# A change to a kernel

A Trainium2 kernel in raw Bass. Each change is traced through the code before it is run; then its result is given, and at the end why.

## The inputs

From the reference program:

~~~python
D_MODEL = 1024
BATCH = 1
SEQ = 256
DEPTH = 2
N_MEM = 256
D_FF = 2816
EPS = 1e-6
GLA_HEADS = 4
GLA_DK = D_MODEL // 2 // GLA_HEADS
GLA_DV = D_MODEL // GLA_HEADS
GLA_GATE_RANK = 16
GLA_GATE_TAU = 16.0
GLA_CHUNK = 64
MLA_HEADS = 8
MLA_Q_RANK = 384
MLA_KV_RANK = 256
MLA_NOPE = 128
MLA_ROPE = 64
MLA_DV = 128
ROPE_BASE = 10000.0
Q_BLOCK = 128
MEM_HEADS = 4
MEM_DH = 128
MEM_Q_WIDTH = MEM_HEADS * MEM_DH
MIX_WIDTH = D_MODEL + MEM_Q_WIDTH
GLA_WIDTHS = (GLA_HEADS * GLA_DK, GLA_HEADS * GLA_DK, GLA_HEADS * GLA_DV,
              GLA_GATE_RANK, GLA_HEADS * GLA_DV, MEM_Q_WIDTH)
GLA_IN = sum(GLA_WIDTHS)
GLA_SPLITS = tuple(int(c) for c in np.cumsum(GLA_WIDTHS)[:-1])
MLA_WIDTHS = (MLA_Q_RANK, MLA_KV_RANK, MLA_ROPE, MEM_Q_WIDTH)
MLA_IN = sum(MLA_WIDTHS)
MLA_SPLITS = tuple(int(c) for c in np.cumsum(MLA_WIDTHS)[:-1])
N_GLA = (DEPTH + 1) // 2
N_MLA = DEPTH // 2
RET_HEADS = 4
RET_QK_DIM = 128
RET_V_DIM = 256
MLSTM_HEADS = 4
MLSTM_QK_DIM = 128
def setup_inputs(seed=0):
    out = dict(first_inputs(seed))
    for name, value in second_inputs(seed + 1).items():
        if name != "x":
            out[name + "_2"] = value
    return out
def setup_inputs(seed=0):
    import zlib
    import numpy as np
    out = dict(_drawn_inputs(seed))
    spreads = {}
    factors = {'ffn1_norm': 3.849,
     'ffn2_norm': 5.106,
     'mix_norm': 2.693,
     'mem_norm': 8.0,
     'memq_norm': 8.0,
     'memk_norm': 8.0,
     'gla_b_alpha': 2.801,
     'gla_out_norm': 5.767,
     'mla_q_norm': 8.0,
     'mla_kv_norm': 8.0,
     'mla_qn_norm': 8.0,
     'mla_qr_norm': 8.0,
     'mla_kn_norm': 8.0,
     'mla_kr_norm': 8.0,
     'b_merge_2': 8.0,
     'conv_b_2': 8.0,
     'ret_norm_g_2': 26.29,
     'mlstm_norm_g_2': 190.991}
    for name, (base, spread) in spreads.items():
        noise = np.random.default_rng([zlib.crc32(name.encode()), seed]).standard_normal(out[name].shape)
        drawn = base * np.exp(spread * noise) if base else spread * noise
        out[name] = __import__('jax').numpy.asarray(drawn.astype(out[name].dtype))
    for name, factor in factors.items():
        out[name] = (out[name] * factor).astype(out[name].dtype)
    return out
~~~

## The kernel

This version passes the check below. Parts that the changes do not touch are left out, as marked.

~~~python
from contextlib import ExitStack
import numpy as np
import concourse.bass as bass
from concourse import mybir
F32 = mybir.dt.float32
F32R = mybir.dt.float32r
BF16 = mybir.dt.bfloat16
U32 = mybir.dt.uint32
ACT = mybir.ActivationFunctionType
ALU = mybir.AluOpType
AX_X = mybir.AxisListType.X
P = 128
T = 256
D = 1024
DT = D // P
FF = 2816
FPAIRS = FF // 256
SLOT = 2048
RING = 3
WARM = 12
PIECES = 4
# ... lines 22 to 26 left out
GLA_TAU = 16.0
LAYERS = 2
DEEP_ALPHA = (2 * LAYERS) ** 0.25
NEG = -3.0e38
FFN_SLOTS = 3 * FPAIRS
# ... lines 32 to 47 left out
B2_IN, B2_RET, B2_ML, B2_OUT, B2_FFN = (
# ... lines 49 to 51 left out
FFN_END = {3: B2, 4: B2 + LAYER2_SLOTS, 5: B2 + 2 * LAYER2_SLOTS}
# ... lines 53 to 78 left out
    at = {name: i + 1 for i, name in enumerate(names)}
    return lambda name, n=0: n * len(names) + at[name]
def build(nc, d_slots, d_x, d_mem, d_params, d_params2, d_consts, d_lngb, d_out):
    with ExitStack() as ctx:
        def sb(name, shape, dt=F32):
            return ctx.enter_context(nc.sbuf_tensor(name, shape, dt))
        def sem(name):
            return ctx.enter_context(nc.semaphore(name))
        raw = sb("raw", [P, RING, SLOT])
        whi = sb("whi", [P, RING, SLOT], F32R)
        wlo = sb("wlo", [P, RING, SLOT], F32R)
        x = sb("x", [P, DT, T])
        sb("pad_in", [P, 8])
        in_hi = sb("in_hi", [P, 12, T], F32R)
        in_lo = sb("in_lo", [P, 12, T], F32R)
        sb("pad_params", [P, 8])
        params = sb("params", [P, NPARAM])
        params2 = sb("params2", [P, LAYERS * NPARAM2])
        consts = sb("consts", [P, NCONST])
# ... lines 98 to 103 stand in the diff
        eps = sb("eps", [P, 2])
        ps = ctx.enter_context(nc.psum_tensor("ps", [P, 8, 512], F32))
        def const(name):
            o, w = CONSTS[name]
# ... lines 108 to 114 left out
        def view(o, *shape):
            n = int(np.prod(shape))
            v = ws[:, o:o + n]
            if len(shape) == 2:
                v = v.rearrange("p (a b) -> p a b", b=shape[1])
            elif len(shape) == 3:
                v = v.rearrange("p (a b c) -> p a b c", b=shape[1], c=shape[2])
            return v
# ... lines 123 to 131 left out
        def bcast(ap, n):
            return ap.unsqueeze(1).to_broadcast([ap.shape[0], n, ap.shape[1]])
        def flat(v):
            return v.rearrange("p a b -> p (a b)")
        ones, ones_half, ident = const("ones"), const("ones_half"), const("ident")
# ... lines 137 to 139 left out
        raw_full = [sem(f"raw_full{j}") for j in range(RING)]
        hi_ready, lo_ready, slot_used = sem("hi_ready"), sem("lo_ready"), sem("slot_used")
# ... lines 142 to 147 left out
        piece_full = [[sem(f"piece{c}_{i}") for i in range(PIECES - 1)] + [raw_full[c]] for c in range(3)]
# ... lines 149 to 168 left out
        hn_stats, hn_var, hn_log, hn_r = sem("hn_stats"), sem("hn_var"), sem("hn_log"), sem("hn_r")
        hn_shift, hn_done, hn_turned = sem("hn_shift"), sem("hn_done"), sem("hn_turned")
        mix_dve, acc_bank = sem("mix_dve"), sem("acc_bank")
# ... lines 172 to 177 stand in the diff
        h_turned, ln_log = sem("h_turned"), sem("ln_log")
        m_stored, m_loaded = sem("m_stored"), sem("m_loaded")
        gb_loaded = [sem("gb1_loaded"), sem("gb2_loaded")]
# ... lines 181 to 185 left out
        def act_hi(act, c, r=0):
            j = c % RING
            act.wait_ge(raw_full[j], 16 * (c // RING + 1) + 16 * r)
            if c >= RING or not isinstance(r, int):
                act.wait_ge(slot_used, c - 2 + 3 * r)
            act.activation(whi[:, j], raw[:, j], ACT.Copy).then_inc(hi_ready, 1)
        def dve_lo(dve, c, r=0):
            j = c % RING
            dve.wait_ge(hi_ready, c + 1 + 3 * r)
            dve.tensor_tensor(wlo[:, j], raw[:, j], whi[:, j].bitcast(F32), ALU.subtract).then_inc(lo_ready, 1)
        def dve_narrow_lo(dve, c, n, at, r=0):
            j = c % RING
            hi, full = (v[:, j].rearrange("p (k w) -> p k w", w=256) for v in (whi, raw))
            dve.wait_ge(hi_ready, c + 1 + 3 * r)
            dve.tensor_tensor(hi[:, :, at:at + n], full[:, :, 0:n], hi[:, :, 0:n].bitcast(F32), ALU.subtract).then_inc(lo_ready, 1)
# ... lines 201 to 205 left out
        def act_piece_hi(act, c, i):
            act.wait_ge(piece_full[c][i], 16)
            w = slice(i * PIECE, (i + 1) * PIECE)
            act.activation(whi[:, c, w], raw[:, c, w], ACT.Copy).then_inc(hi_ready if i == PIECES - 1 else piece_hi, 1)
        def dve_piece_lo(dve, c, i):
            if i == PIECES - 1:
                dve.wait_ge(hi_ready, c + 1)
# ... lines 213 to 215 left out
            dve.tensor_tensor(wlo[:, c, w], raw[:, c, w], whi[:, c, w].bitcast(F32), ALU.subtract)\
                .then_inc(lo_ready if i == PIECES - 1 else piece_lo, 1)
        def pe_piece(pe, c, k):
            i, part = divmod(k, DT // PIECES)
            if part == 0:
                if i == PIECES - 1:
                    pe.wait_ge(lo_ready, c + 1)
                else:
                    pe.wait_ge(piece_lo, (PIECES - 1) * c + i + 1)
        def pe_weight(pe, out, j, o, hi, lo, start, stop, n=P):
# ... lines 226 to 228 left out
        def pe_pair(pe, out, j, at=range(DT)):
            for m in range(2):
                for k in range(DT):
                    last = pe_weight(pe, out[:, m * T:(m + 1) * T], j, k * 256 + m * P, in_hi[:, at[k]], in_lo[:, at[k]],
                                     k == 0, k == DT - 1)
            return last
# ... lines 235 to 278 left out
        def pe_acc_slot(pe, j, hi, lo, first=False):
# ... lines 280 to 284 left out
        def act_split(act, src, hi):
            act.activation(hi, src, ACT.Copy).then_inc(split_hi, 1)
        def dve_split(dve, n, src, hi, lo):
            dve.wait_ge(split_hi, n + 1)
            dve.tensor_tensor(lo, src, hi.bitcast(F32), ALU.subtract).then_inc(split_lo, 1)
# ... lines 290 to 292 left out
        def act_rms_factor(act, n, sums, factor, dim, exact=False):
# ... lines 294 to 309 left out
        SQUARE_STEPS = 7
        def pool_squares(pool, n, ready, src, sq, step, done):
            first = n * (SQUARE_STEPS - 1)
# ... lines 313 to 327 left out
        h_hi = sb("h_hi", [P, 2, T], F32R)
        h_lo = sb("h_lo", [P, 2, T], F32R)
        LASTF = FPAIRS - 1
        last_hi, last_lo = in_hi[:, 8:10], in_lo[:, 8:10]
        def is_first(f):
            return isinstance(f, int) and f == 0
        def ffn_banks(f):
            up0, sums = (3, 6) if is_first(f) else (6, 3)
            return banks(up0, 1, 512), banks(sums, 1, T)
        def pair(v):
            return v.rearrange("p (a b) -> p a b", a=2)
        def pe_ffn(pe, f, c, r3, parts=None, between=None):
            fb = f * FPAIRS
            up0_ps, ffn_sums = ffn_banks(f)
            def gate(i, s, i3, out):
                pe.wait_ge(lo_ready, c + s + 1 + 3 * r3 + 3 * i3)
                pe.wait_ge(ffn_silu, fb + i)
                pe_pair(pe, out, (c + s) % RING).then_inc(slot_used, 1)
            def up(i, s, i3, out):
                pe.wait_ge(lo_ready, c + s + 1 + 3 * r3 + 3 * i3)
                pe.wait_ge(ffn_mul, fb + i)
                pe_pair(pe, out, (c + s) % RING).then_inc(slot_used, 1)
            def down(i, s, i3, hi, lo, first=False):
                pe.wait_ge(lo_ready, c + s + 1 + 3 * r3 + 3 * i3)
                pe.wait_ge(ffn_hl, fb + i + 1)
                pe_acc_slot(pe, (c + s) % RING, lambda kk: hi[:, kk], lambda kk: lo[:, kk], first).then_inc(slot_used, 1)
# ... lines 354 to 359 left out
            else:
                hi_part, lo_part = parts or (lambda k: pe.wait_ge(fin_hi, DT * f + k + 1),
                                             lambda k: pe.wait_ge(fin_lo, DT * f + k + 1))
                pe.wait_ge(lo_ready, c + 2 + 3 * r3)
# ... lines 364 to 386 left out
            pe.wait_ge(lo_ready, c + FFN_SLOTS + 3 * r3)
            pe.wait_ge(ffn_hl, fb + FPAIRS)
            pe_acc_last(pe, (c + FFN_SLOTS - 1) % RING, lambda kk: last_hi[:, kk], lambda kk: last_lo[:, kk])
        x_tok = x[:, :, :].rearrange("p a b -> p (a b)").rearrange("p (t h n) -> p t h n", t=2, h=2)
# ... lines 391 to 394 left out
        def act_first_hi(act, c, u):
            j = c % RING
            act.wait_ge(raw_full[j], 16 * (c // RING + 1))
            act.activation(first_hi(u), raw[:, j], ACT.Copy).then_inc(hi_ready, 1)
        def dve_first_lo(dve, c, u):
            j = c % RING
            dve.wait_ge(hi_ready, c + 1)
            dve.tensor_tensor(first_lo(u), raw[:, j], first_hi(u).bitcast(F32), ALU.subtract).then_inc(lo_ready, 1)
        def turn_bank(m, t, h):
            return ps[:, 4 + h if m % 2 else 2 * t + h, :]
        def pe_turn_y(pe, m, t):
            for h in range(2):
                pe.wait_ge(y_done, 4 * m + 2 * t + h + 1)
                for k in range(4):
                    last = pe.transpose(turn_bank(m, t, h)[:, k * P:(k + 1) * P], x_tok[:, t, h, k * P:(k + 1) * P], ident)
                last.then_inc(y_turned, 1)
        def act_tok_hi(act, m, t):
            for h in range(2):
                act.wait_ge(y_turned, 4 * m + 2 * t + h + 1)
                src = turn_bank(m, t, h).rearrange("p (a b) -> p a b", a=4)
                act.activation(in_hi[:, 4 * h:4 * h + 4, t * P:(t + 1) * P], src, ACT.Copy).then_inc(tok_hi, 1)
        def dve_tok_lo(dve, m, t):
            for h in range(2):
# ... lines 418 to 420 left out
                dve.tensor_tensor(in_lo[:, k, a], src, in_hi[:, k, a].bitcast(F32), ALU.subtract).then_inc(tok_lo, 1)
        def pe_tok_half(pe, out, w_hi, w_lo, t, pause=None, then=None):
# ... lines 423 to 434 left out
        def pe_first_pair(pe, outs, m, c, half):
            for t in range(2):
                a, o = slice(t * P, (t + 1) * P), outs[t]
                for g in range(2):
                    w_hi, w_lo = first_hi(g), first_lo(g)
                    if t == 0:
                        pe.wait_ge(lo_ready, c + g + 1)
                    pe.wait_ge(tok_hi, 4 * m + 2 * t + g + 1)
                    for kk in range(4):
                        k, w = 4 * g + kk, slice(kk * 512, kk * 512 + 512)
                        pe.matmul(o, in_hi[:, k, a], w_hi[:, w], start=(k == 0), stop=False, skip_group_check=True)
                        pe.matmul(o, in_hi[:, k, a], w_lo[:, w], start=False, stop=False, skip_group_check=True)
                    if t == 0 and g == 1:
                        pe_turn_y(pe, m, 1)
                    pe.wait_ge(tok_lo, 4 * m + 2 * t + g + 1)
                    for kk in range(4):
                        k, w = 4 * g + kk, slice(kk * 512, kk * 512 + 512)
                        last = pe.matmul(o, in_lo[:, k, a], w_hi[:, w], start=False, stop=(k == DT - 1), skip_group_check=True)
                    if t == 1:
# ... lines 454 to 463 stand in the diff
            return last
        def pe_ffn_tok(pe, f, c, m_in, m_out):
            fb = f * FPAIRS
            up0_ps, ffn_sums = ffn_banks(f)
            def gate(i, s, i3):
                pe.wait_ge(lo_ready, c + s + 1 + 3 * i3)
                pe.wait_ge(ffn_silu, fb + i)
                pe_pair(pe, gate_ps, (c + s) % RING).then_inc(slot_used, 1)
            def up(i, s, i3):
                pe.wait_ge(lo_ready, c + s + 1 + 3 * i3)
                pe.wait_ge(ffn_mul, fb + i)
                pe_pair(pe, up_ps, (c + s) % RING).then_inc(slot_used, 1)
            def down(i, s, i3, first=False):
                pe.wait_ge(lo_ready, c + s + 1 + 3 * i3)
# ... lines 478 to 482 left out
            if m_in is None:
                pe.wait_ge(lo_ready, c + 2)
# ... lines 485 to 498 left out
            else:
# ... lines 500 to 506 left out
                last.then_inc(h_turned, 1)
# ... lines 508 to 515 left out
            s9, s10 = c + FFN_SLOTS - 2, c + FFN_SLOTS - 1
            pe.wait_ge(lo_ready, s9 + 1)
            pe.wait_ge(ffn_hl, fb + LASTF)
            for h in range(2):
                pe_down_part(pe, s9 % RING, h_hi, h_lo, 0, h)
            pe.wait_ge(lo_ready, s10 + 1)
            pe.wait_ge(ffn_hl, fb + LASTF + 1)
            for h in range(2):
                pe_down_part(pe, s10 % RING, last_hi, last_lo, 0, h).then_inc(down_half, 1)
            for h in range(2):
                last = pe_down_part(pe, s9 % RING, h_hi, h_lo, 1, h)
            last.then_inc(slot_used, 1)
            pe_down_part(pe, s10 % RING, last_hi, last_lo, 1, 0).then_inc(down_half, 1)
            if m_out is not None:
                pe_turn_y(pe, m_out, 0)
            pe_down_part(pe, s10 % RING, last_hi, last_lo, 1, 1).then_inc(slot_used, 1)
        def wait_down(dve, f, t, h):
            if t == 1 and h == 1:
# ... lines 534 to 539 stand in the diff
            for k in range(DT):
                tiles(act, k)
                act_ffn_in_tile(act, gain, k)
        def dve_ffn_in(dve, f, gain, k):
            dve.wait_ge(fin_hi, DT * f + k + 1)
            dve.scalar_tensor_tensor(in_lo[:, k], x[:, k], par(gain, k), in_hi[:, k].bitcast(F32), ALU.mult, ALU.subtract)\
# ... lines 546 to 559 left out
        def act_ffn(act, f, c, r3, normed, after_first=None, then=None):
            fb = f * FPAIRS
            def silu(i, gate_slots, src):
# ... lines 563 to 569 left out
                act.activation(out, src, ACT.Silu).then_inc(ffn_silu, 1)
            def hidden_hi(i, used, hi):
                act.wait_ge(ffn_mul, fb + i + 1)
                if used is not None:
                    act.wait_ge(slot_used, used + c + 3 * r3)
                act.activation(flat(hi), hidden, ACT.Copy).then_inc(ffn_hh, 1)
# ... lines 576 to 582 left out
            if normed:
                act_log_exp(act)
                act.wait_ge(fin_sums, f + 1)
                act.activation(stat[:, :], ffn_banks(f)[1], ACT.Ln, scale=1.0 / D, bias=eps[:, 0:1]).then_inc(fin_log, 1)
                act.wait_ge(fin_log, f + 1)
                act.activation(stat[:, :], stat[:, :], ACT.Exp, scale=-0.5).then_inc(fin_factor, 1)
# ... lines 589 to 595 left out
            else:
                act.wait_ge(h_turned, f - 3)
                act.activation(flat(h_hi), ps[:, 3, :], ACT.Copy).then_inc(ffn_hh, 1)
# ... lines 599 to 623 left out
        def dve_ffn(dve, f, c, r3, normed, before_last=None, then=None):
            fb = f * FPAIRS
            def gate(i, gate_slots, src):
                if normed:
                    dve.wait_ge(slot_used, gate_slots + c + 3 * r3)
                    dve.wait_ge(ffn_silu, fb + i)
                    dve.tensor_tensor(pair(gate_n), pair(src), bcast(stat[:, :], 2), ALU.mult).then_inc(ffn_gate, 1)
                    dve.wait_ge(ffn_silu, fb + i + 1)
                    dve.tensor_tensor(pair(silu_t), pair(silu_t), bcast(stat[:, :], 2), ALU.mult).then_inc(ffn_scaled, 1)
            def mul(i, up_slots, src=up_ps):
                dve.wait_ge(slot_used, up_slots + c + 3 * r3)
                if normed:
                    dve.wait_ge(ffn_scaled, fb + i + 1)
                else:
                    dve.wait_ge(ffn_silu, fb + i + 1)
                dve.wait_ge(ffn_hl, fb + i)
                if len(src.shape) == 2:
                    dve.tensor_tensor(hidden, silu_t, src, ALU.mult).then_inc(ffn_mul, 1)
                else:
                    dve.tensor_tensor(pair(hidden), pair(silu_t), src, ALU.mult).then_inc(ffn_mul, 1)
            def hidden_lo(i, hi, lo):
                dve.wait_ge(ffn_hh, fb + i + 1)
                src = ps[:, 3, :] if isinstance(i, int) and i == 0 and not normed else hidden
                dve.tensor_tensor(flat(lo), src, flat(hi).bitcast(F32), ALU.subtract).then_inc(ffn_hl, 1)
# ... lines 648 to 680 left out
        def dve_add(dve, i, slots, scale, then=None):
# ... lines 682 to 790 left out
        def pe_head_norm(pe, n, sq, sums=head_sums, mat=None, squares=None):
# ... lines 792 to 842 left out
        def act_mem(act, c, n, e):
            def evict(s):
                if s == 2:
                    act.wait_ge(wide_half, W_MEM[n] + 1)
                else:
                    act.wait_ge(slot_used, c + s + 1)
                src = ps[:, 4 + (e + s) % 3, :]
                if s < 2:
                    act.activation(flat(mem_k[:, 2 * s:2 * s + 2]), src, ACT.Copy).then_inc(evicted, 1)
                else:
                    act.activation(mem_v[:, s - 2], src, ACT.Copy).then_inc(evicted, 1)
# ... lines 854 to 1030 left out
        def act_gla(act):
            c = L0_IN
            def used(s):
# ... lines 1034 to 1073 left out
            act.activation(g_decay, chunks(g_b)[:, :, GLA_C - 1:GLA_C].rearrange("p g c -> p (g c)"), ACT.Exp,
                           scale=1.0 / GLA_TAU).then_inc(gla_act, 1)
# ... lines 1076 to 1231 left out
        m_in = view(0, 10, T)
# ... lines 1233 to 1269 left out
        def pe_mla(pe):
# ... lines 1271 to 1290 left out
            def chunk(i):
# ... lines 1292 to 1297 left out
                if i in TOK:
                    places = KV_AT if i < 2 else CQ_AT
                    for t in range(2):
                        o, a = out[:, t * 512:(t + 1) * 512], slice(t * P, (t + 1) * P)
                        for k, at in enumerate(places):
                            first = k * 1024 + 512 * i if i < 2 else k * 512
# ... lines 1304 to 1322 left out
            def sums(i):
# ... lines 1324 to 1521 left out
        def dve_mla(dve):
# ... lines 1523 to 1543 left out
            def scale(n):
# ... lines 1545 to 1596 left out
            dve.tensor_tensor(m_qr, m_qr, bcast(const("cos_m"), 4), ALU.mult).then_inc(mla_dve, 1)
            dve.wait_ge(mla_dve, MD("qr_c"))
            dve.tensor_tensor(m_qr, m_qr, m_qr_t, ALU.add).then_inc(mla_dve, 1)
# ... lines 1600 to 1630 left out
        def pe_values2(pe, v, sums=None):
# ... lines 1632 to 1661 left out
        def act_head_r(act, n):
# ... lines 1663 to 1665 left out
            act.activation(hn_scale[:, :], hn_scale[:, :], ACT.Exp, scale=-0.5).then_inc(hn_r, 1)
# ... lines 1667 to 1676 left out
        def act_head_norm(act, n, out):
            act.wait_ge(hn_shift, 2 * n + 2)
            for t in range(2):
                for h in range(HEADS):
                    g = 4 * t + h
                    last = act.activation(out[:, t, h * 256:(h + 1) * 256], head_out(t, h), ACT.Identity,
                                          scale=hn_scale[:, g:g + 1], bias=hn_bias[:, g:g + 1])
# ... lines 1684 to 1692 left out
        def act_head_hi(act, n, gain, k0, m, at):
            act.wait_ge(hn_turned, 2 * n + 1 + k0 // 4)
            for k in range(k0, k0 + m):
                last = act.activation(in_hi[:, at + k - k0], head_turned(n, k), ACT.Copy, scale=gain(k))
            last.then_inc(split_hi, 1)
        def dve_head_lo(dve, n, sp, gain, k0, m, at):
            dve.wait_ge(split_hi, sp + 1)
            for k in range(k0, k0 + m):
                last = dve.scalar_tensor_tensor(in_lo[:, at + k - k0], head_turned(n, k), gain(k),
                                                in_hi[:, at + k - k0].bitcast(F32), ALU.mult, ALU.subtract)
            last.then_inc(split_lo, 1)
        LN_SUMS = 12
        ln_parts6 = sb("ln_parts6", [P, 2, 24])
        ln_mv = sb("ln_mv", [P, 2, 2])
        ln_r = sb("ln_r", [P, 2])
# ... lines 1708 to 1715 stand in the diff
            q, r = 4 * l + 2 * which + t, ln_r[:, t:t + 1]
            act.wait_ge(ln_mean, q + 1)
            act.activation(r, ln_mv[:, t, 1:2], ACT.Ln, bias=eps[:, 1:2]).then_inc(ln_log, 1)
            act.wait_ge(ln_log, q + 1)
            act.activation(r, r, ACT.Exp, scale=-0.5).then_inc(ln_rstd, 1)
        def dve_ln_tok(dve, l, which, t, stats, parts):
# ... lines 1722 to 1727 left out
            for h in range(2):
                v = x_tok[:, t, h]
                dve.scalar_tensor_tensor(v, v, ln_mv[:, t, 0:1], g[:, h], ALU.subtract, ALU.mult).then_inc(ln_centred, 1)
            dve.wait_ge(ln_rstd, q + 1)
            for h in range(2):
                v = x_tok[:, t, h]
                dve.wait_ge(ln_centred, 2 * q + h + 1)
                dve.scalar_tensor_tensor(v, v, ln_r[:, t:t + 1], b[:, h], ALU.mult, ALU.add).then_inc(y_done, 1)
# ... lines 1736 to 1754 left out
        def dve_entry(dve, t, h):
            wait_down(dve, 3, t, h)
            dve.wait_ge(x_tok_set, 1)
            v = x_tok[:, t, h]
# ... lines 1759 to 1765 stand in the diff
            sp = SPLIT_B2 + l * SPLITS2
            def run(a, b):
                for s in range(a, b):
                    pe.wait_ge(lo_ready, B2 + s + 1 + 3 * r3)
                    pe.wait_ge(evicted, E_B2 + pair2(s) - 2 + er)
                    pe_pair(pe, bank2(s), (B2 + s) % RING).then_inc(slot_used, 1)
            def wide(a, g):
                pe.wait_ge(lo_ready, B2 + a + g + 1 + 3 * r3)
# ... lines 1774 to 1776 left out
            pe_first_pair(pe, (bank2(S_RV0), bank2(S_RV0 + 1)), 2 * l, B2 + 3 * r3, True)
            run(S_RQK, S_GATES)
            pe.wait_ge(lo_ready, B2 + S_GATES + 1 + 3 * r3)
# ... lines 1780 to 1819 left out
            def proj(c, bank, at, ready):
                for i in range(4):
                    pe.wait_ge(lo_ready, c + i + 1 + 3 * r3)
# ... lines 1823 to 1845 left out
            pe.wait_ge(lo_ready, c + 1)
            for k in range(DT):
                ready(k)
                w = slice(k * 256, k * 256 + 256)
                for t in range(2):
                    o, a = ps[:, 0, t * 256:(t + 1) * 256], slice(t * P, (t + 1) * P)
                    pe.matmul(o, in_hi[:, k, a], whi[:, c % RING, w], start=(k == 0 and t == 0), stop=False,
                              skip_group_check=True)
                    pe.matmul(o, in_hi[:, k, a], wlo[:, c % RING, w], start=False, stop=False, skip_group_check=True)
                    last = pe.matmul(o, in_lo[:, k, a], whi[:, c % RING, w], start=False, stop=False, skip_group_check=True)
            last.then_inc(slot_used, 1)
            def out_tile(i, t, pause=None, then=None):
                pe.wait_ge(lo_ready, c + i + 1)
                j = (c + i) % RING
                return pe_tok_half(pe, ps[:, out_bank(i, t), :], whi[:, j], wlo[:, j], t, pause, then)
            out_tile(1, 0)
            out_tile(1, 1).then_inc(slot_used, 1)
            out_tile(2, 0).then_inc(out_half, 1)
            out_tile(3, 0).then_inc(out_half, 1)
# ... lines 1865 to 1871 stand in the diff
            def ret_gain(k):
                return par2(l, "ret_g", k)
            def ml_gain(k):
                return par2(l, "ml_g", k)
            def used(s):
# ... lines 1877 to 1879 left out
            def copy(s, out, func=ACT.Copy):
                hi(s)
                used(s)
                src = bank2(s) if len(out.shape) == 2 else pair(bank2(s))
                act.activation(out, src, func).then_inc(evicted, 1)
            def copy_turned(s):
                hi(s)
                used(s)
# ... lines 1888 to 1890 left out
                act.activation(r_swap[64:128, p], pair(bank2(s))[0:64], ACT.Copy).then_inc(evicted, 1)
# ... lines 1892 to 1924 left out
            act.activation(rows[0:4, ROW_B], ps[64:68, 7, 0:T], ACT.Copy).then_inc(ml_act, 1)
            act.activation(rows[0:4, ROW_M], ps[96:100, 7, 0:T], ACT.Copy).then_inc(ml_act, 1)
# ... lines 1927 to 1929 left out
            act.activation(rows[0:4, ROW_E], rows[0:4, ROW_E], ACT.Exp, scale=-1.0).then_inc(ml_act, 1)
# ... lines 1931 to 1940 left out
            act.activation(small[:, 48:64], ps[:, 7, 256:272], ACT.Copy).then_inc(ml_act, 1)
# ... lines 1942 to 1960 left out
            act.activation(scores2, scores2, ACT.Exp, scale=-1.0).then_inc(ml_act, 1)
# ... lines 1962 to 2008 left out
            act_first_hi(act, B2_FFN + 3 * r3, 0)
            act_first_hi(act, B2_FFN + 1 + 3 * r3, 1)
            act_log_exp(act)
            act_ln_rstd(act, l, 0, 0)
            act_tok_hi(act, 2 * l + 1, 0)
# ... lines 2014 to 2020 stand in the diff
                act_ln_rstd(act, l, 1, 1)
        def layer2_dve(dve, l):
            r3 = l * (LAYER2_SLOTS // RING)
# ... lines 2024 to 2028 left out
            def turn(p):
                v, w = r_qk[:, 2 * p:2 * p + 2], r_swap[:, 2 * p:2 * p + 2]
                dve.wait_ge(evicted, E_B2 + pair2(S_RQK) + p + 1 + er)
                dve.tensor_tensor(v, v, bcast(const("cos_r"), 2), ALU.mult).then_inc(ret_dve, 1)
                dve.tensor_tensor(w, w, bcast(const("sin_r"), 2), ALU.mult).then_inc(ret_dve, 1)
                dve.wait_ge(ret_dve, TD(f"sin{p}", l))
                dve.tensor_tensor(v, v, w, ALU.add).then_inc(ret_dve, 1)
# ... lines 2036 to 2072 left out
            dve.tensor_tensor(rows[0:4, ROW_I], rows[0:4, ROW_I], rows[0:4, ROW_B], ALU.add).then_inc(ml_dve, 1)
            dve.tensor_tensor(rows[0:4, ROW_F], rows[0:4, ROW_F], rows[0:4, ROW_M], ALU.add).then_inc(ml_dve, 1)
# ... lines 2075 to 2078 left out
            dve.tensor_tensor_scan(rows[0:4, ROW_B], ones_row, rows[0:4, ROW_F], 0.0,
                                   ALU.mult, ALU.add).then_inc(ml_dve, 1)
            dve.wait_ge(ml_dve, LD("b", l))
            dve.tensor_tensor(rows[0:4, ROW_A], rows[0:4, ROW_I], rows[0:4, ROW_B], ALU.subtract).then_inc(ml_dve, 1)
# ... lines 2083 to 2152 left out
            def ret_out(i):
# ... lines 2154 to 2156 left out
                dve.tensor_tensor(v, v, pair(ps[:, i, :]), ALU.mult).then_inc(mix_dve, 1)
            def mix(i):
# ... lines 2159 to 2161 left out
                dve.tensor_tensor(w, w, pair(ps[:, 4 + i, :]), ALU.mult).then_inc(mix_dve, 1)
                dve.wait_ge(mix_dve, XD(f"ml{i}", l))
                dve.tensor_tensor(v, v, w, ALU.add).then_inc(mix_dve, 1)
# ... lines 2165 to 2202 left out
            dve_first_lo(dve, B2_FFN + 3 * r3, 0)
            out(1, 0)
            out(1, 1)
            dve_first_lo(dve, B2_FFN + 1 + 3 * r3, 1)
            out(2, 0)
            out(3, 0)
            dve_ln_tok(dve, l, 0, 0, 6, 4)
            out(2, 1)
            dve_tok_lo(dve, 2 * l + 1, 0)
# ... lines 2212 to 2218 stand in the diff
            if l < LAYERS - 1:
                dve_first_lo(dve, FFN_END[l + 4] + 1, 1)
            else:
# ... lines 2222 to 2247 left out
        def _(sp):
            sp.dma_start(params[:, :], d_params).then_inc(loaded, 16)
            for c in range(3):
                for i in range(PIECES):
                    w = slice(i * PIECE, (i + 1) * PIECE)
                    sp.dma_start(raw[:, c, w], d_slots[c][:, w]).then_inc(piece_full[c][i], 16)
# ... lines 2254 to 2257 left out
            for j in range(RING):
                sp.wait_ge(lo_ready, 1 + j)
                sp.dma_start(raw[:, j], d_slots[RING + j]).then_inc(raw_full[j], 16)
            sp.dma_start(consts[:, P:], d_consts[0][:, P:]).then_inc(consts_loaded, 16)
            sp.dma_start(params2[:, :], d_params2).then_inc(consts_loaded, 16)
            with sp.Fori(2, SLOTS // RING) as i:
                for j in range(RING):
                    sp.wait_ge(lo_ready, 3 * i + (j - 2))
                    sp.dma_start(raw[:, j], d_slots[bass.ds(3 * i + j, 1)].rearrange("a p n -> p (a n)"))\
                        .then_inc(raw_full[j], 16)
# ... lines 2268 to 2293 left out
        def _(act):
            def act_x_tok(e):
                e.wait_ge(x_turned, 1)
                e.activation(x[:, :, :].rearrange("p a b -> p (a b)"), banks(0, 4, 2048), ACT.Copy).then_inc(x_tok_set, 1)
# ... lines 2298 to 2360 left out
        def _(pe):
# ... lines 2362 to 2376 left out
            for l in range(LAYERS):
                layer2_pe(pe, l)
def _pairs(w):
    n = w.shape[1]
    return [w[:, i:i + 256].reshape(8, 128, 256).transpose(1, 0, 2).reshape(128, SLOT) for i in range(0, n, 256)]
def _wides(w):
    out = []
    for i in range(0, w.shape[1], 512):
        a = w[:, i:i + 512].reshape(2, 4, 128, 512).transpose(0, 2, 1, 3).reshape(2, 128, SLOT)
        out += [a[0], a[1]]
    return out
def _accs(w):
    return [w[i:i + 256].reshape(2, 128, 1024).transpose(1, 0, 2).reshape(128, SLOT) for i in range(0, w.shape[0], 256)]
def _pad(a):
    out = np.zeros((128, SLOT), np.float32)
    out[:, :a.shape[1]] = a
# ... lines 2393 to 2399 stand in the diff
def _columns(v):
    return v.reshape(-1, 128).transpose(1, 0)
def _constants():
    f = np.float32
# ... lines 2404 to 2410 left out
    put("ident", np.eye(128, dtype=f))
    put("chunk_scan", np.tile((np.arange(1024) % GLA_C != 0).astype(f), (128, 1)))
    before = (i[:, None] <= i[None]).astype(f)
# ... lines 2414 to 2437 left out
def kernel(**inputs):
# ... lines 2439 to 2441 left out
    slots = []
# ... lines 2443 to 2485 left out
        for name, src in (("ffn1_norm", "ffn1_norm"), ("ffn2_norm", "ffn2_norm"), ("mix_norm", "mix_norm"),
                          ("mem_norm", "mem_norm"), ("memq", "memq_norm"), ("memk", "memk_norm")):
# ... lines 2488 to 2513 left out
~~~

## The check

Each version is built for the chip and then run in the instruction-level simulator with its race detector on. The run must end, and the outputs must be finite and agree with the reference within bounds. A version can fail by a data race, a semaphore race, a deadlock, NaN or inf, wrong values, a read of memory that it has not written, or a refusal by the build. The simulator fills memory that was never written with NaN and refuses most reads of bytes that still belong to an earlier tile. The race detector takes semaphore waits and drains, with what follows from them, as order. Queue order serves between TensorE's matmuls and transposes, except in the row-tile case below; on another engine it does not order a compute instruction's write after an earlier compute instruction's read, whatever the distance. It also counts as data races, when nothing orders them, two engines on one PSUM bank and 32-partition quadrant, reads included; two matmuls from different row tiles of one tiling mode into one bank and quadrant; and two Pool instructions in which different Q7 cores both read or both write the same 16 partitions, the cores being counted from each operand's start partition. A wait on an engine's compute instruction covers its earlier compute instructions. Most reads of SBUF or PSUM bytes last written under another tensor's name are refused, padding included.

## Change 1, to the kernel above

~~~diff
--- before.py
+++ after.py
@@ -98,6 +98,8 @@
         ws_at = -(-nc.sbuf_base // 32) * 32
         ws = sb("ws", [P, 9 * 2048])
         first_w = nc.alloc_sbuf_tensor_at("first_w", [P, 4, SLOT], F32R, offset=ws_at + 10240 * 4)
+        sum_hi = nc.alloc_sbuf_tensor_at("sum_hi", [P, 4, 512], F32R, offset=ws_at + 2048 * 4)
+        sum_lo = nc.alloc_sbuf_tensor_at("sum_lo", [P, 4, 512], F32R, offset=ws_at + 6144 * 4)
         zeros = sb("zeros", [P, 512], BF16)
         stat = sb("stat", [P, T])
         small = sb("small", [P, 64])
@@ -172,6 +174,11 @@
         x_turned, x_tok_set = sem("x_turned"), sem("x_tok_set")
         down_half, out_half = sem("down_half"), sem("out_half")
         wide_half = sem("wide_half")
+        sw_silu, sw_mul, sw_db = sem("sw_silu"), sem("sw_mul"), sem("sw_db")
+        sw_diff, sw_sums, sw_sums_hi, sw_sums_lo = sem("sw_diff"), sem("sw_sums"), sem("sw_sums_hi"), sem("sw_sums_lo")
+        sw_copied, sw_side, sw_x = sem("sw_copied"), sem("sw_side"), sem("sw_x")
+        sw_p_hi, sw_p_lo, sw_q_hi, sw_q_lo = sem("sw_p_hi"), sem("sw_p_lo"), sem("sw_q_hi"), sem("sw_q_lo")
+        sw_hh, sw_hl, sw_m1, sw_parts, sw_joined = sem("sw_hh"), sem("sw_hl"), sem("sw_m1"), sem("sw_parts"), sem("sw_joined")
         ln_sum, ln_stats, ln_mean, ln_rstd, ln_centred = (
             sem("ln_sum"), sem("ln_stats"), sem("ln_mean"), sem("ln_rstd"), sem("ln_centred"))
         y_done, y_turned, tok_hi, tok_lo = sem("y_done"), sem("y_turned"), sem("tok_hi"), sem("tok_lo")
@@ -454,10 +461,11 @@
                         last.then_inc(slot_used, 1)
                     elif g == 1 and half:
                         last.then_inc(wide_half, 1)
-        def pe_down_part(pe, j, hi, lo, t, h, first=False):
+        BY_ROWS, BY_BLOCKS = ((0, 512), (1024, 1536)), ((0, 1536), (1024, 512))
+        def pe_down_part(pe, j, hi, lo, t, h, first=False, at=BY_ROWS):
             o, a = ps[:, 2 * t + h, :], slice(t * P, (t + 1) * P)
             for kk in range(2):
-                w = slice(kk * D + h * 512, kk * D + h * 512 + 512)
+                w = slice(at[kk][h], at[kk][h] + 512)
                 pe.matmul(o, hi[:, kk, a], whi[:, j, w], start=(first and kk == 0), stop=False, skip_group_check=True)
                 pe.matmul(o, hi[:, kk, a], wlo[:, j, w], start=False, stop=False, skip_group_check=True)
                 last = pe.matmul(o, lo[:, kk, a], whi[:, j, w], start=False, stop=False, skip_group_check=True)
@@ -534,6 +542,267 @@
                 dve.wait_ge(slot_used, FFN_END[f])
             else:
                 dve.wait_ge(down_half, 3 * (f - 3) + 2 * t + h + 1)
+        SW = FPAIRS - 2
+        HALVES = 2 * LASTF
+        sums = view(0, 4, 512)
+        side, side0 = view(4096, 8, P), view(10240, 8, P)
+        hidden_sw, silu_sw = view(5120, 512), view(5632, 512)
+        p_hi, p_lo = (flat(v[:, 10:12]).rearrange("p (n c) -> p n c", c=P) for v in (in_hi, in_lo))
+        q_hi, q_lo = (flat(v[:, :, :]).rearrange("p (n c) -> p n c", c=P) for v in (h_hi, h_lo))
+        W11, W22, W21, W12 = (slice(512 * i, 512 * i + 512) for i in range(4))
+        THREE = slice(0, 1536)
+        BANK_M1, BANK_M5, BANK_M6, BANK_M7 = 5, 6, 7, 3
+        def half_ps(n):
+            bank = {1: 6, HALVES - 1: 5}.get(n, 4) if isinstance(n, int) else 4
+            return ps[:, bank, :]
+        def side_m(v, m):
+            return v[:, 1:4:2] if m else v[:, 0:8:7]
+        def thirds(v):
+            return v.rearrange("p (a b) -> p a b", b=P)
+        def pe_ffn_sw(pe, l, c, m_in, m_out):
+            def half(s, i3, n):
+                pe.wait_ge(lo_ready, c + s + 1 + 3 * i3)
+                if isinstance(n, int) and n == HALVES - 1:
+                    pe.wait_ge(sw_joined, JOINED * l + 2)
+                elif not isinstance(n, int) or n > 1:
+                    pe.wait_ge(sw_silu, (HALVES + 1) * l + 1 + n)
+                pe_pair(pe, half_ps(n), (c + s) % RING).then_inc(slot_used, 1)
+            def product(bank, x_hi, x_lo, w_hi, w_lo, first):
+                o = ps[:, bank, :]
+                pe.matmul(o, x_hi, w_hi, start=first, stop=False, skip_group_check=True)
+                pe.matmul(o, x_hi, w_lo, start=False, stop=False, skip_group_check=True)
+                return pe.matmul(o, x_lo, w_hi, start=False, stop=False, skip_group_check=True)
+            def down_a(i, s, i3, first=False):
+                j = (c + s) % RING
+                pe.wait_ge(lo_ready, c + s + 1 + 3 * i3)
+                pe.wait_ge(sw_p_lo, SW * l + i + 1)
+                for n, (bank, w) in enumerate(((BANK_M1, W11), (0, W21), (1, W22))):
+                    last = product(bank, p_hi[:, n], p_lo[:, n], whi[:, j, w], wlo[:, j, w], first)
+                last.then_inc(slot_used, 1)
+            def down_b(i, first=False):
+                pe.wait_ge(sw_q_lo, SW * l + i + 1)
+                pe.wait_ge(sw_sums_lo, SW * l + i + 1)
+                if first:
+                    pe.wait_ge(sw_silu, (HALVES + 1) * l + 3)
+                for n, (bank, w) in enumerate(((2, 3), (BANK_M6, 2), (BANK_M5, 0), (BANK_M7, 1))):
+                    last = product(bank, q_hi[:, n], q_lo[:, n], sum_hi[:, w], sum_lo[:, w], first)
+                last.then_inc(sw_db, 1)
+            pe_first_pair(pe, (ps[:, 6, :], ps[:, 7, :]), m_in, c, False)
+            half(2, 0, 0)
+            pe.wait_ge(sw_mul, (HALVES + 1) * l + 1)
+            for kk in range(2):
+                for t in range(2):
+                    last = pe.transpose(ps[:, 3, kk * T + t * P:kk * T + (t + 1) * P],
+                                        hidden_sw[:, t * 256 + kk * P:t * 256 + (kk + 1) * P], ident)
+            last.then_inc(h_turned, 1)
+            half(3, 0, 1)
+            down_a(0, 4, 0, True)
+            down_b(0, True)
+            with pe.Fori(1, SW) as i:
+                half(2, i, 2 * i)
+                down_a(i, 3, i)
+                half(4, i, 2 * i + 1)
+                down_b(i)
+            half(2 + 3 * SW, 0, HALVES - 2)
+            half(3 + 3 * SW, 0, HALVES - 1)
+            s9, s10 = c + FFN_SLOTS - 2, c + FFN_SLOTS - 1
+            pe.wait_ge(lo_ready, s9 + 1)
+            pe.wait_ge(sw_hl, 3 * l + 1)
+            for h in range(2):
+                pe_down_part(pe, s9 % RING, h_hi, h_lo, 0, h, at=BY_BLOCKS)
+            pe.wait_ge(lo_ready, s10 + 1)
+            pe.wait_ge(sw_hl, 3 * l + 3)
+            for h in range(2):
+                pe_down_part(pe, s10 % RING, last_hi, last_lo, 0, h, at=BY_BLOCKS).then_inc(down_half, 1)
+            pe_down_part(pe, s9 % RING, h_hi, h_lo, 1, 0, at=BY_BLOCKS)
+            pe.wait_ge(sw_parts, l + 1)
+            pe_down_part(pe, s9 % RING, h_hi, h_lo, 1, 1, at=BY_BLOCKS).then_inc(slot_used, 1)
+            pe_down_part(pe, s10 % RING, last_hi, last_lo, 1, 0, at=BY_BLOCKS).then_inc(down_half, 1)
+            if m_out is not None:
+                pe_turn_y(pe, m_out, 0)
+            pe_down_part(pe, s10 % RING, last_hi, last_lo, 1, 1, at=BY_BLOCKS).then_inc(slot_used, 1)
+        def act_ffn_sw(act, l, c, r3):
+            c3 = c + 3 * r3
+            def evict(n, slots):
+                src = half_ps(n)
+                act.wait_ge(slot_used, c3 + slots)
+                act.wait_ge(sw_mul, (HALVES + 1) * l + n + 1)
+                act.activation(silu_sw[:, 0:T], src[:, 0:T], ACT.Silu)
+                act.activation(silu_sw[:, T:], src[:, T:], ACT.Copy).then_inc(sw_silu, 1)
+            def three_hi(s, i3):
+                j = (c + s) % RING
+                act.wait_ge(raw_full[j], 16 * ((c + s) // RING + 1) + 16 * (r3 + i3))
+                act.wait_ge(slot_used, c + s - 2 + 3 * r3 + 3 * i3)
+                act.activation(whi[:, j, THREE], raw[:, j, THREE], ACT.Copy).then_inc(hi_ready, 1)
+            def p_high(i, used, src=side):
+                act.wait_ge(sw_x, SW * l + i + 1)
+                if used is not None:
+                    act.wait_ge(slot_used, c3 + used)
+                act.activation(p_hi[:, 0:3], src[:, 0:3], ACT.Copy).then_inc(sw_p_hi, 1)
+            def q_high(i, src=side):
+                if not (isinstance(i, int) and i == 0):
+                    act.wait_ge(sw_db, SW * l + i)
+                act.activation(q_hi, src[:, 3:7], ACT.Copy).then_inc(sw_q_hi, 1)
+            def sums_high(i):
+                act.wait_ge(sw_sums, SW * l + i + 1)
+                if not (isinstance(i, int) and i == 0):
+                    act.wait_ge(sw_db, SW * l + i)
+                act.activation(sum_hi[:, :, :], sums, ACT.Copy).then_inc(sw_sums_hi, 1)
+            def hidden_high(n, hi, w):
+                act.wait_ge(sw_mul, (HALVES + 1) * l + n + 2)
+                act.activation(hi, hidden_sw[:, w], ACT.Copy).then_inc(sw_hh, 1)
+            act_hi(act, c + 3, r3)
+            act.wait_ge(slot_used, c3 + 2)
+            act.activation(pair(silu_sw), ps[:, 6:8, 0:256], ACT.Silu).then_inc(sw_silu, 1)
+            three_hi(4, 0)
+            evict(0, 3)
+            sums_high(0)
+            act.wait_ge(h_turned, l + 1)
+            for m in range(2):
+                last = act.activation(side_m(side0, m), thirds(ps[:, 3, m * T:(m + 1) * T]), ACT.Copy)
+            last.then_inc(sw_copied, 1)
+            p_high(0, None, side0)
+            q_high(0, side0)
+            act_hi(act, c + 5, r3)
+            evict(1, 4)
+            three_hi(6, 0)
+            act_hi(act, c + 7, r3)
+            p_high(1, 5)
+            q_high(1)
+            sums_high(1)
+            with act.Fori(1, SW - 1) as i:
+                evict(2 * i, 3 * i + 3)
+                act_hi(act, c + 5, r3 + i)
+                three_hi(6, i)
+                evict(2 * i + 1, 3 * i + 5)
+                act_hi(act, c + 7, r3 + i)
+                p_high(i + 1, 4 + 3 * i)
+                q_high(i + 1)
+                sums_high(i + 1)
+            evict(HALVES - 4, FFN_SLOTS - 6)
+            act_hi(act, c + FFN_SLOTS - 4, r3)
+            act_hi(act, c + FFN_SLOTS - 3, r3)
+            evict(HALVES - 3, FFN_SLOTS - 4)
+            act_hi(act, c + FFN_SLOTS - 2, r3)
+            act.wait_ge(sw_db, SW * (l + 1))
+            hidden_high(HALVES - 3, flat(h_hi), slice(0, 2 * T))
+            act.activation(sums[:, 0], ps[:, BANK_M1, :], ACT.Copy).then_inc(sw_m1, 1)
+            evict(HALVES - 2, FFN_SLOTS - 3)
+            act_hi(act, c + FFN_SLOTS - 1, r3)
+            hidden_high(HALVES - 2, last_hi[:, 0], slice(0, T))
+            evict(HALVES - 1, FFN_SLOTS - 2)
+            hidden_high(HALVES - 1, last_hi[:, 1], slice(T, 2 * T))
+            if l < LAYERS - 1:
+                act_first_hi(act, FFN_END[l + 4], 0)
+            if l < LAYERS - 1:
+                act_first_hi(act, FFN_END[l + 4] + 1, 1)
+        def dve_ffn_sw(dve, l, c, r3):
+            c3 = c + 3 * r3
+            def mul(n, out):
+                dve.wait_ge(sw_silu, (HALVES + 1) * l + n + 2)
+                dve.tensor_tensor(out, thirds(silu_sw[:, 0:T]), thirds(silu_sw[:, T:]), ALU.mult).then_inc(sw_mul, 1)
+            def three_lo(s, i3):
+                j = (c + s) % RING
+                dve.wait_ge(hi_ready, c3 + s + 1 + 3 * i3)
+                dve.tensor_tensor(wlo[:, j, THREE], raw[:, j, THREE], whi[:, j, THREE].bitcast(F32), ALU.subtract).then_inc(lo_ready, 1)
+            def weight_sums(i, s, i3):
+                j = (c + s) % RING
+                dve.wait_ge(raw_full[j], 16 * ((c + s) // RING + 1) + 16 * (r3 + i3))
+                if l or not isinstance(i, int) or i:
+                    dve.wait_ge(sw_sums_lo, SW * l + i)
+                dve.tensor_tensor(sums[:, 0:2], bcast(raw[:, j, W12], 2), raw[:, j, 0:1024].rearrange("p (a b) -> p a b", a=2),
+                                  ALU.subtract).then_inc(sw_diff, 1)
+                dve.wait_ge(sw_diff, 2 * SW * l + 2 * i + 1)
+                dve.tensor_tensor(sums[:, 2], raw[:, j, W11], sums[:, 1], ALU.subtract).then_inc(sw_diff, 1)
+                dve.wait_ge(sw_diff, 2 * SW * l + 2 * i + 2)
+                dve.tensor_tensor(sums[:, 3], raw[:, j, W21], sums[:, 2], ALU.subtract).then_inc(sw_sums, 1)
+            def sums_low(i):
+                dve.wait_ge(sw_sums_hi, SW * l + i + 1)
+                dve.tensor_tensor(sum_lo[:, :, :], sums, sum_hi[:, :, :].bitcast(F32), ALU.subtract).then_inc(sw_sums_lo, 1)
+            def side_first(i, v=side):
+                dve.tensor_tensor(v[:, 6], v[:, 7], v[:, 0], ALU.subtract).then_inc(sw_side, 1)
+            def side_rest(i, v=side):
+                dve.wait_ge(sw_side, 2 * SW * l + 2 * i + 1)
+                dve.tensor_tensor(v[:, 4:6], v[:, 6:8], bcast(v[:, 3], 2), ALU.add).then_inc(sw_side, 1)
+                dve.wait_ge(sw_side, 2 * SW * l + 2 * i + 2)
+                dve.tensor_tensor(v[:, 2], v[:, 1], v[:, 4], ALU.subtract).then_inc(sw_x, 1)
+            def p_low(i, src=side):
+                dve.wait_ge(sw_p_hi, SW * l + i + 1)
+                dve.tensor_tensor(p_lo[:, 0:3], src[:, 0:3], p_hi[:, 0:3].bitcast(F32), ALU.subtract).then_inc(sw_p_lo, 1)
+            def q_low(i, src=side):
+                dve.wait_ge(sw_q_hi, SW * l + i + 1)
+                dve.tensor_tensor(q_lo, src[:, 3:7], q_hi.bitcast(F32), ALU.subtract).then_inc(sw_q_lo, 1)
+            def second_half(i):
+                mul(2 * i - 1, side_m(side, 1))
+                dve.wait_ge(sw_mul, (HALVES + 1) * l + 2 * i + 1)
+                side_rest(i)
+            def hidden_low(i, hi, lo, w):
+                dve.wait_ge(sw_hh, 3 * l + i + 1)
+                dve.tensor_tensor(lo, hidden_sw[:, w], hi.bitcast(F32), ALU.subtract).then_inc(sw_hl, 1)
+            dve_lo(dve, c + 2, r3)
+            dve_lo(dve, c + 3, r3)
+            weight_sums(0, 4, 0)
+            dve.wait_ge(slot_used, c3 + 2)
+            dve.wait_ge(sw_silu, (HALVES + 1) * l + 1)
+            dve.tensor_tensor(pair(hidden_sw), pair(silu_sw), ps[:, 6:8, 256:512], ALU.mult).then_inc(sw_mul, 1)
+            three_lo(4, 0)
+            mul(0, side_m(side, 0))
+            dve.wait_ge(sw_copied, l + 1)
+            side_first(0, side0)
+            side_rest(0, side0)
+            p_low(0, side0)
+            q_low(0, side0)
+            dve.wait_ge(sw_mul, (HALVES + 1) * l + 2)
+            side_first(1)
+            sums_low(0)
+            dve_lo(dve, c + 5, r3)
+            second_half(1)
+            weight_sums(1, 6, 0)
+            three_lo(6, 0)
+            p_low(1)
+            dve_lo(dve, c + 7, r3)
+            q_low(1)
+            sums_low(1)
+            with dve.Fori(1, SW - 1) as i:
+                dve.wait_ge(sw_q_lo, SW * l + i + 1)
+                mul(2 * i, side_m(side, 0))
+                dve.wait_ge(sw_mul, (HALVES + 1) * l + 2 * i + 2)
+                side_first(i + 1)
+                weight_sums(i + 1, 6, i)
+                dve_lo(dve, c + 5, r3 + i)
+                three_lo(6, i)
+                second_half(i + 1)
+                dve_lo(dve, c + 7, r3 + i)
+                p_low(i + 1)
+                q_low(i + 1)
+                sums_low(i + 1)
+            mul(HALVES - 4, thirds(hidden_sw[:, 0:T]))
+            dve_lo(dve, c + FFN_SLOTS - 4, r3)
+            dve_lo(dve, c + FFN_SLOTS - 3, r3)
+            mul(HALVES - 3, thirds(hidden_sw[:, T:2 * T]))
+            dve_lo(dve, c + FFN_SLOTS - 2, r3)
+            hidden_low(0, flat(h_hi), flat(h_lo), slice(0, 2 * T))
+            xs = [[x_tok[:, t, h] for h in range(2)] for t in range(2)]
+            dve.wait_ge(sw_m1, l + 1)
+            dve.tensor_tensor(sums[:, 1], sums[:, 0], ps[:, BANK_M6, :], ALU.add).then_inc(sw_joined, 1)
+            dve.scalar_tensor_tensor(xs[0][0], xs[0][0], DEEP_ALPHA, sums[:, 0], ALU.mult, ALU.add).then_inc(sw_joined, 1)
+            dve.wait_ge(sw_joined, JOINED * l + 1)
+            dve.tensor_tensor(sums[:, 2], sums[:, 1], ps[:, BANK_M5, :], ALU.add).then_inc(sw_joined, 1)
+            dve.tensor_tensor(sums[:, 3], sums[:, 1], ps[:, BANK_M7, :], ALU.add).then_inc(sw_parts, 1)
+            dve.wait_ge(sw_hl, 3 * l + 1)
+            mul(HALVES - 2, thirds(hidden_sw[:, 0:T]))
+            dve.wait_ge(sw_joined, JOINED * l + 3)
+            dve.scalar_tensor_tensor(xs[0][1], xs[0][1], DEEP_ALPHA, sums[:, 2], ALU.mult, ALU.add).then_inc(sw_joined, 1)
+            dve_lo(dve, c + FFN_SLOTS - 1, r3)
+            hidden_low(1, last_hi[:, 0], last_lo[:, 0], slice(0, T))
+            dve.scalar_tensor_tensor(xs[1][1], xs[1][1], DEEP_ALPHA, sums[:, 2], ALU.mult, ALU.add).then_inc(sw_joined, 1)
+            mul(HALVES - 1, thirds(hidden_sw[:, T:2 * T]))
+            hidden_low(2, last_hi[:, 1], last_lo[:, 1], slice(T, 2 * T))
+            dve.wait_ge(sw_parts, l + 1)
+            dve.scalar_tensor_tensor(xs[1][0], xs[1][0], DEEP_ALPHA, sums[:, 3], ALU.mult, ALU.add).then_inc(sw_joined, 1)
+            if l < LAYERS - 1:
+                dve_first_lo(dve, FFN_END[l + 4], 0)
+        JOINED = 6
         def act_ffn_in_tile(act, gain, k):
             act.activation(in_hi[:, k], x[:, k], ACT.Copy, scale=par(gain, k)).then_inc(fin_hi, 1)
         def act_ffn_in(act, gain, tiles):
@@ -1708,8 +1977,8 @@
         gains = [view(6144, 2, 2, 512), view(8192, 2, 2, 512)]
         def out_bank(i, t):
             return i - 2 if i >= 2 and t else i
-        def dve_ln_add(dve, l, i, v, new, t, part):
-            dve.scalar_tensor_tensor(v, v, DEEP_ALPHA, new, ALU.mult, ALU.add).then_inc(ln_sum, 1)
+        def dve_ln_add(dve, l, i, v, new, t, part, scale=DEEP_ALPHA):
+            dve.scalar_tensor_tensor(v, v, scale, new, ALU.mult, ALU.add).then_inc(ln_sum, 1)
             dve.wait_ge(ln_sum, LN_SUMS * l + i)
             dve.bn_stats(ln_parts6[:, t, 6 * part:6 * part + 6], v).then_inc(ln_stats, 1)
         def act_ln_rstd(act, l, which, t):
@@ -1759,7 +2028,8 @@
             dve.scalar_tensor_tensor(v, ps[:, 2 * t + h, :], 0.5, v, ALU.mult, ALU.add).then_inc(y_done, 1)
         def dve_ln2_add(dve, l, t, h):
             wait_down(dve, l + 4, t, h)
-            dve_ln_add(dve, l, 9 + 2 * t + h, x_tok[:, t, h], ps[:, 2 * t + h, :], t, h)
+            dve.wait_ge(sw_joined, JOINED * (l + 1))
+            dve_ln_add(dve, l, 9 + 2 * t + h, x_tok[:, t, h], ps[:, 2 * t + h, :], t, h, 1.0)
         def layer2_pe(pe, l):
             r3 = l * (LAYER2_SLOTS // RING)
             er = l * PAIRS2
@@ -1865,7 +2135,7 @@
             pe.wait_ge(ln_sum, LN_SUMS * l + 4)
             out_tile(2, 1).then_inc(slot_used, 1)
             out_tile(3, 1, 4, lambda: pe_turn_y(pe, 2 * l + 1, 0)).then_inc(slot_used, 1)
-            pe_ffn_tok(pe, l + 4, B2_FFN + 3 * r3, 2 * l + 1, 2 * l + 2 if l < LAYERS - 1 else None)
+            pe_ffn_sw(pe, l, B2_FFN + 3 * r3, 2 * l + 1, 2 * l + 2 if l < LAYERS - 1 else None)
         def layer2_act(act, l):
             r3 = l * (LAYER2_SLOTS // RING)
             n = 2 * l
@@ -2014,7 +2284,7 @@
             act_hi(act, B2_FFN + 2, r3)
             act_ln_rstd(act, l, 0, 1)
             act_tok_hi(act, 2 * l + 1, 1)
-            act_ffn(act, l + 4, B2_FFN, r3, False)
+            act_ffn_sw(act, l, B2_FFN, r3)
             act_log_exp(act)
             act_ln_rstd(act, l, 1, 0)
             if l == LAYERS - 1:
@@ -2212,7 +2482,7 @@
             out(3, 1)
             dve_ln_tok(dve, l, 0, 1, 8, 4)
             dve_tok_lo(dve, 2 * l + 1, 1)
-            dve_ffn(dve, l + 4, B2_FFN, r3, False)
+            dve_ffn_sw(dve, l, B2_FFN, r3)
             for h in range(2):
                 dve_ln2_add(dve, l, 0, h)
             dve_ln_tok(dve, l, 1, 0, 10, 2)
@@ -2393,7 +2663,17 @@
     return out
 def _ffn(gate, up, down, by_tokens=False):
     g, u, d = _pairs(gate), _pairs(up), _accs(down)
-    out = _wides(np.concatenate([gate[:, :256], up[:, :256]], axis=1)) if by_tokens else [g[0], u[0]]
+    if by_tokens:
+        def half(i, m):
+            w = slice(256 * i + 128 * m, 256 * i + 128 * m + 128)
+            return _pairs(np.concatenate([gate[:, w], up[:, w]], axis=1))[0]
+        a, b = ([half(i, m) for i in range(FPAIRS)] for m in range(2))
+        d = [np.concatenate([v[:, 0:512], v[:, 1536:2048], v[:, 1024:1536], v[:, 512:1024]], axis=1) for v in d]
+        out = _wides(np.concatenate([gate[:, :256], up[:, :256]], axis=1)) + [a[1], b[1], d[0]]
+        for i in range(1, FPAIRS - 2):
+            out += [a[i + 1], d[i], b[i + 1]]
+        return out + [a[FPAIRS - 1], b[FPAIRS - 1], d[FPAIRS - 2], d[FPAIRS - 1]]
+    out = [g[0], u[0]]
     for i in range(FPAIRS - 1):
         out += [g[i + 1], u[i + 1], d[i]]
     return out + [d[FPAIRS - 1]]
~~~

### Trace

**Step 1. Hunks in order.**
- Allocation: `sum_hi` and `sum_lo`, F32R `[P,4,512]`, alias `ws` floats 2048–4095 and 6144–8191.
- Nineteen semaphores `sw_*`.
- `pe_down_part` takes column offsets `at`.
- New block: views `sums` (ws 0–2047), `side` (4096–5119), `hidden_sw`, `silu_sw` (5120–6143), `side0` (10240–11263). `p_*` alias planes 10–11 of `in_hi`/`in_lo`; `q_*` alias `h_hi`/`h_lo`. Three engine programs follow.
- `dve_ln_add` gains `scale`; `dve_ln2_add` waits `sw_joined` and uses 1.0.
- Three call sites switch to the `_sw` programs.
- `_ffn` repacks slots for `by_tokens`.

**Step 2. Is the host order what PE consumes?** FPAIRS=11, LASTF=10, SW=9, HALVES=20. The list is 2 wides, a1, b1, d0, then for i=1..8 a[i+1], d[i], b[i+1], then a10, b10, d9, d10: 2+3+24+4=33=FFN_SLOTS. PE at i=1 takes slots 5, 6, 7; at i=8 slots 26, 27, 28; then 29, 30, 31, 32. They match. `slot_used` ends trip i at c+5+3i, so c+29 after i=8, and 33 overall.

**Step 3. Are the block products right?** A slot holds B11, B22, B21, B12. `BY_BLOCKS` gives kk=0 offsets 0 and 1536, kk=1 offsets 1024 and 512, which fit. `side_m` puts A11, A21 at 0, 7 and A12, A22 at 1, 3. Then v6=A21−A11, v4=v6+A22, v5=A21+A22, v2=A12−v4. The sums are s0=B12−B11, s1=B12−B22, s2=B11−s1, s3=B21−s2. Bank 5 gets A11·B11, bank 0 A12·B21, bank 1 v2·B22, bank 2 A22·s3, bank 7 v5·s0, bank 6 v4·s2, bank 3 v6·s1. With M1, M6, M5, M7 joined as printed, C11=M1+bank0, C12=M1+M6+M5+bank1, C21=M1+M6+M7+bank2, and C22=bank3+M1+M6+M5. These are the Winograd identities, signs included (both factors of M7 are negated). `sums[:, 3]` takes bank 3 before the last pairs enter it, since PE waits `sw_parts`.

**Step 4. Prologue banks.** `pe_first_pair` fills 6 and 7. ACT reads them after `slot_used` c+2, DVE after `sw_silu` 1, and PE's transposes and half 1 (bank 6) come after `sw_mul` 1. Half 0 uses bank 4, formerly a turn bank; its readers finished because the first pair waited every `tok_hi` and `tok_lo`. Bank 3 transposes are copied before `sw_copied`; `down_b(0)` waits `sw_q_lo`, which follows that. Bank 6 is reused only after `sw_silu` 21l+3, the increment of `evict(1)`. No collision remains.

**Step 5. Could the prologue deadlock?** DVE does lo 2, lo 3 (ACT hi 3 needs `slot_used` c+1, from the first pair), `weight_sums(0)`, then the first mul. ACT silus, hi 4, evict 0, `sums_high(0)`, waits `h_turned`, copies, then waits `sw_x` 1. DVE reaches `side_rest(0)` after `sw_copied`. `p_low(0)` and lo 4 let `down_a(0)` run, giving c+5, which hi 7 needs. `second_half(1)` needs evict 1, which needs only half 1 and mul 0. `p_high(1)` then sees `sw_x` 2. It drains.

**Step 6. Loop trips.** At i=1 on ACT: evict 2 waits c+6 (half 2) and `sw_mul` 3 (mul 1); hi 8, hi 9 (needs c+7 from `down_a(1)`); evict 3 waits c+8 and `sw_mul` 4; hi 10; `p_high(2)` waits c+7. DVE: mul 2, sums 2, lo 8, lo 9, mul 3, lo 10. ACT has issued hi 8 and 9 before evict 3, so no cycle. At i=4 evict 8 waits c+15, PE's 3+12. At i=7, hi reaches slot 28 and `p_high(8)` waits c+25, from `down_a(7)`. Lo counts run 8, 9, 10 … 28, then 29–32, in order.

**Step 7. Buffer reuse in the loop.** Does `mul(2*i, side_m(side, 0))` overwrite bytes still being split? DVE queue order alone would not do, but `dve.wait_ge(sw_q_lo, SW * l + i + 1)` covers `q_low(i)`, which followed ACT's `sw_q_hi`, and that covers `p_high`. `p_hi` waits PE's `slot_used`; `q_hi` and `sum_hi` wait `sw_db`. `sums` is rewritten after `sw_sums_lo`, which follows `sw_sums_hi`. `silu_sw` waits `sw_mul`. Every dependent pair within `weight_sums` and `side_rest` has a DVE self-wait, as the VectorE page requires because its DRAIN does not protect a read after a write.

**Step 8. Can the ring refill `raw` under `weight_sums`?** SP refills after the slot's `lo_ready`; `weight_sums(i + 1, 6, i)` precedes `three_lo(6, i)` on DVE and waits `raw_full` itself. `three_hi` leaves columns 1536–2047 of `whi` stale, but `down_a` reads only W11, W21, W22. Slots 31 and 32 use full `act_hi`/`dve_lo`.

**Step 9. Tail.** Evict 16 waits c+27, evict 17 c+29, evict 18 c+30, evict 19 c+31; all equal PE's counts. `h_hi` is rewritten after `sw_db` 9(l+1). Bank 5 is copied by ACT, then half 19 overwrites it after `sw_joined` 6l+2, which follows `sw_m1`. `sw_joined` increments number six per layer, matching JOINED. `sw_hh` and `sw_hl` have three each. mul 18 waits `sw_hl` 3l+1 before rewriting `hidden_sw`. The joins take one PSUM input each, as the PSUM page demands. `sw_joined` 6(l+1) is waited before ln2 reads `x_tok`.

**Step 10. Aliases.** `side0` lies on `first_w`: it is written after `h_turned`, which follows the first pair's matmuls, and read under `ws`; the next `first_w` writes come after the tail waits. `sum_lo` lies on `gains[0]`, used by the first norm; the norm's reads end before `y_done`, which PE, ACT and then `sw_sums_hi` follow. `gains[1]` at 8192 is untouched. The DMA that reloads gains for layer 1 is left out, so its timing against `sum_lo` cannot be judged. Attention's use of ws 0–8191 is also partly left out, but all its outputs pass through the projection that precedes this block.

**Step 11. Build.** No SBUF is added. Stepped slices `0:8:7` and `1:4:2` select two planes each. Start flags: each bank's first product covers all 512 columns with `start`, so later accumulations find set bits. The total of semaphores is left out.

**Step 12. Weighing.** No printed line fails. The riskiest access is `sum_lo` over `gains[0]`, closed for the norm's reads by the `y_done`→`tok_hi`→`sw_sums_hi` chain, with the unseen reload as remaining doubt. Rounding growth from the sums should be small with the hi/lo splits. The forecast is a pass.

Verdict before the run: it passes the check (chance of passing: 77 in 100).

### Result

The version passed the check. It also gave the right result on a Trainium2 chip.

## Why change 1 passed

A near version failed with a data race:

~~~text
PsumBankConflict: PSUM bank conflict (core 0): DVE READ(ps) and the earlier Activation READ(ps) both use PSUM bank 5, partitions 0-31, and nothing orders them: the earlier instruction is Activation instruction #736 and engine DVE is only synchronized with Activation instructions through #735.
Prior Instruction I-1503 : ACT Activation out=[dt.float32@ws_set:[[18432, 128], [1, 512]]] in=[dt.float32@ps_set+2560:[[4096, 128], [1, 512]], 0, 1, 0] func=ActivationFunctionType.Copy  update:S[sw_m1]++1
[cut]
~~~

From that version to this one:

~~~diff
--- before.py
+++ after.py
@@ -784,9 +784,8 @@
             hidden_low(0, flat(h_hi), flat(h_lo), slice(0, 2 * T))
             xs = [[x_tok[:, t, h] for h in range(2)] for t in range(2)]
-            dve.wait_ge(sw_db, SW * (l + 1))
-            dve.scalar_tensor_tensor(xs[0][0], xs[0][0], DEEP_ALPHA, ps[:, BANK_M1, :], ALU.mult, ALU.add).then_inc(sw_joined, 1)
             dve.wait_ge(sw_m1, l + 1)
             dve.tensor_tensor(sums[:, 1], sums[:, 0], ps[:, BANK_M6, :], ALU.add).then_inc(sw_joined, 1)
-            dve.wait_ge(sw_joined, JOINED * l + 2)
+            dve.scalar_tensor_tensor(xs[0][0], xs[0][0], DEEP_ALPHA, sums[:, 0], ALU.mult, ALU.add).then_inc(sw_joined, 1)
+            dve.wait_ge(sw_joined, JOINED * l + 1)
             dve.tensor_tensor(sums[:, 2], sums[:, 1], ps[:, BANK_M5, :], ALU.add).then_inc(sw_joined, 1)
             dve.tensor_tensor(sums[:, 3], sums[:, 1], ps[:, BANK_M7, :], ALU.add).then_inc(sw_parts, 1)
~~~

The place most easily broken is PSUM bank 5 in the tail. ACT evacuates it with `act.activation(sums[:, 0], ps[:, BANK_M1, :], ACT.Copy).then_inc(sw_m1, 1)`, and DVE needs the same product for `xs[0][0]`. In the near version DVE read `ps[:, BANK_M1, :]` itself after waiting only on `sw_db`. That orders DVE after PE's products, but not against ACT's copy. The message names that pair: a DVE read and the ACT copy that updates `sw_m1`, both on bank 5, with DVE synchronized only through the preceding ACT instruction.

The rule is stated by the PSUM page and by the message: two engines on one bank and quadrant collide, reads included, even though neither changes data.

Here DVE first executes `dve.wait_ge(sw_m1, l + 1)`, and `xs[0][0]` takes `sums[:, 0]` from SBUF. DVE therefore no longer reads bank 5 in the tail: `sums[:, 2]` reads `BANK_M5`, which is bank 6. Since the join now increments `sw_joined` first, its wait drops to `JOINED * l + 1`. PE's last half overwrites bank 5 only after `JOINED * l + 2`; that value is reached by the join plus the `xs[0][0]` update, and the bank 5 evacuation by ACT lies before both through `sw_m1`.

The trace in hindsight. The forecast was right. Step 9 decided it: ACT copies bank 5, and half 19 overwrites it only behind `sw_joined`, which follows `sw_m1`. It did not spell out that DVE no longer reads that bank, which is what the near version got wrong. Step 3 is false in "bank 7 v5·s0" and "bank 6 v4·s2": `down_b` puts v4·s2 in bank 7 (`BANK_M6`) and v5·s0 in bank 6 (`BANK_M5`); its named sums still hold. Step 10's gains reload and attention's use of `ws`, and step 11's semaphore total, rested on left-out lines; the pass settles them for the checker, and the chip result was right.

To carry over. When a PSUM result is evacuated by one engine and also used by another, check for a semaphore between the two accesses even if both only read; a wait on the producing matmul does not order them.
